# A change to a kernel

A Trainium2 kernel in raw Bass for eight cores. Each change is traced through the code before it is run; then its result is given, and at the end why.

## The inputs

From the reference program:

~~~python
D_MODEL = 1024
BATCH = 1
SEQ = 1024
DEPTH = 1
CHUNK = 64
Q_BLOCK = 128
HEAD_DIM = 64
NORM_EPS = 1e-6
DA_HEADS = 4
DA_QK_WIDTH = DA_HEADS * 2 * HEAD_DIM
DA_V_WIDTH = DA_HEADS * 2 * HEAD_DIM
SW_HEADS = 8
SW_KV_HEADS = 2
SW_WINDOW = 128
SW_PREV_CHUNKS = SW_WINDOW // CHUNK - 1
SW_Q_WIDTH = SW_HEADS * HEAD_DIM
SW_KV_WIDTH = SW_KV_HEADS * HEAD_DIM
SSM_INNER = D_MODEL
SSM_HEAD_DIM = 64
SSM_HEADS = SSM_INNER // SSM_HEAD_DIM
SSM_GROUPS = 2
SSM_STATE = 128
SSM_CONV = 4
SSM_CONV_DIM = SSM_INNER + 2 * SSM_GROUPS * SSM_STATE
MLP_HIDDEN = 4 * D_MODEL
N_BRANCHES = 3
IN_SPLITS = (DA_QK_WIDTH, DA_QK_WIDTH, DA_V_WIDTH,
             SW_Q_WIDTH, SW_KV_WIDTH, SW_KV_WIDTH,
             SSM_INNER, SSM_CONV_DIM, SSM_HEADS,
             N_BRANCHES * D_MODEL)
D_IN_PROJ = sum(IN_SPLITS)
BRANCH_WIDTHS = (DA_V_WIDTH, SW_Q_WIDTH, SSM_INNER)
BRANCH_IN = sum(BRANCH_WIDTHS)
N_ALIBI_HEADS = SW_HEADS + DA_HEADS
SW_SLOPES = ALIBI_SLOPES[:SW_HEADS]
~~~

The reference program's inputs, by name, type and shape, before any split over the cores:

~~~text
x: float32 [1, 1024, 1024]
c: float32 [1, 1024]
ada_w: float32 [1, 1024, 6144]
ada_b: float32 [1, 6144]
norm_mix_g: float32 [1, 1024]
w_in: float32 [1, 1024, 7952]
da_lambda_q1: float32 [1, 64]
da_lambda_k1: float32 [1, 64]
da_lambda_q2: float32 [1, 64]
da_lambda_k2: float32 [1, 64]
da_subln_g: float32 [1, 128]
sw_sinks: float32 [1, 8]
ssm_conv_w: float32 [1, 4, 1536]
ssm_conv_b: float32 [1, 1536]
ssm_dt_bias: float32 [1, 16]
ssm_A_log: float32 [1, 16]
ssm_D: float32 [1, 16]
ssm_norm_g: float32 [1, 1024]
w_branch: float32 [1, 2048, 1024]
w_out: float32 [1, 1024, 1024]
norm_mlp_g: float32 [1, 1024]
w_mlp1: float32 [1, 1024, 4096]
w_mlp2: float32 [1, 4096, 1024]
final_norm_g: float32 [1024]
~~~

## The kernel

This version passes the check below. Parts that the changes do not touch are left out, as marked.

~~~python
from contextlib import ExitStack
import numpy as np
import concourse.bass as bass
from concourse import mybir
F32 = mybir.dt.float32
F32R = mybir.dt.float32r
ALU = mybir.AluOpType
ACT = mybir.ActivationFunctionType
AX = mybir.AxisListType
CORES = 8
P = 128
T = 1024
D = 1024
KT = D // P
NB = T // P
OWN = T - P
HALF = 512
EPS = 1e-6
HD = 64
DA_HEADS = 4
# ... lines 21 to 25 left out
TAPS = 4
LAM_INIT = 0.8 - 0.6 * 1.0
DA_OUT = 1.0 - LAM_INIT
SCALE = HD ** -0.5
NEG = -1.0e30
CW = P + TAPS
# ... lines 32 to 52 left out
UNITS = [u for _, us in JOB_UNITS for u in us]
_at = UNITS.index("out00")
UNITS[_at:_at + 8] = [f"out{h}{2 * part + i}" for part in range(2) for h in range(2) for i in range(2)]
UNIT = {u: n for n, u in enumerate(UNITS)}
UNITS_OF = {name: [UNIT[u] for u in us] for name, us in JOB_UNITS}
LAST_UNIT = {}
for _j, _name in enumerate(JOBS):
    LAST_UNIT[_name] = max([UNIT[u] for _, us in JOB_UNITS[:_j + 1] for u in us])
N_UNITS = len(UNITS)
RAW = 4
MORE_RAW = 6
RAW_STAGES = [(0, RAW), ((UNIT["gate_a00"] + RAW) // RAW * RAW, RAW + 3)]
RAW_STAGES.append((RAW_STAGES[1][0] + 2 * RAW_STAGES[1][1], RAW + MORE_RAW))
RAW_SLOT, RAW_LOAD = [], []
for _n in range(N_UNITS):
    _from, _count = [stage for stage in RAW_STAGES if stage[0] <= _n][-1]
    RAW_SLOT.append((_n - _from) % _count)
    RAW_LOAD.append(RAW_SLOT.count(RAW_SLOT[-1]))
SPLIT = 5
WHOLE = [UNIT[u] for name, us in JOB_UNITS if name in ("branch_a0", "branch_a1") for u in us]
SPLIT_UNITS = [n for n in range(N_UNITS) if n not in WHOLE]
SPLIT_COUNT = [sum(m not in WHOLE for m in range(n + 1)) for n in range(N_UNITS)]
ADA_SUMS = [(s, h) for s in range(2, 6) for h in range(2)]
ADA_PIECES = 4
ADA_RING = 4
MIX_PIECES = 2 * KT
MIX_BUFFERS = 8
# ... lines 80 to 93 stand in the diff
_c = {True: 0, False: 0}
for _n in range(N_UNITS):
    _c[lo_on_pool(_n)] += _n not in WHOLE
    LO_COUNT.append(_c[lo_on_pool(_n)])
C_GMIX, C_GMLP, C_GSSM = 0, 8, 16
# ... lines 99 to 110 left out
K_ID, K_TRI, K_LOW, K_SUM, K_ALL = 0, P, 2 * P, 3 * P, 3 * P + HEADS
CHANNEL_TILES = 16
class Steps:
    def __init__(self, eng, sem):
        self.eng, self.sem, self.k = eng, sem, 0
    def mark(self, ins):
        ins.then_inc(self.sem, 1)
        self.k += 1
    def settle(self):
        self.eng.wait_ge(self.sem, self.k)
def build(nc, x_in, x_own_in, mix_in, ada_in, w_in, dt_in, par_in, con_in, da_tab, sw_tab, lam_in, fin_in, out):
    with ExitStack() as ctx:
        def sb(name, shape, dt=F32):
            return ctx.enter_context(nc.sbuf_tensor(name, shape, dt))
        h_hi = sb("h_hi", [P, KT, T], F32R)
        h_lo = sb("h_lo", [P, KT, T], F32R)
# ... lines 127 to 129 left out
        area = sb("area", [P, 8, T])
        ring = sb("ring", [P, ADA_RING, T])
        gates = sb("gates", [P, 3, T])
        maps = sb("maps", [P, 3, T])
# ... lines 134 to 136 left out
        bias = sb("bias", [P, T])
# ... lines 138 to 143 left out
        ones = sb("ones", [P, P])
        eps = sb("eps", [P, 1])
        dt_shift = sb("dt_shift", [P, 1])
        mod = sb("mod", [P, MODS])
        a_mix = sb("a_mix", [P, KT])
        a_mlp = sb("a_mlp", [P, KT])
# ... lines 150 to 155 left out
        mxp = sb("mxp", [P, 4])
# ... lines 157 to 159 left out
        sums = sb("sums", [P, 8])
        id_ = con[:, K_ID:K_ID + P]
# ... lines 162 to 167 left out
        dtm = maps[:, 2, :].rearrange("p (n x) -> p n x", n=8)
        ssm_state = bias
        a_tiles = bias[:, 0:HALF]
        tok, xd, btok = (2, 3), (4, 5), (6, 7)
        raw_units = [raw[:, n] for n in range(RAW)] + [area[:, 0], area[:, 1], area[:, 2], swb[:], maps[:, 0], maps[:, 1]]
        residual_rows, gate_mix_rows, gate_mlp_rows = area[:, 6, :], area[:, 7, :], ybuf[:]
# ... lines 174 to 179 stand in the diff
        st0, ms = st[:, 0:HALF], st[:, HALF:T]
        mix_columns = ms[:, 3 * P:3 * P + 2 * KT]
        mod_columns = ms[:, 2 * P:2 * P + MODS]
        rstd = tr[:]
        x1_rstd = st[:, 0:P]
        square_sums = acc[1][:].rearrange("p (c x) -> p c x", c=NB)
        squares = [maps[:, 0], maps[:, 1], xtok[:]]
        partial_sums = [maps[:, 2], gates[:, 2]]
        w_dt = ybuf[:, HALF:HALF + 2 * KT * HEADS].rearrange("p (k h) -> p k h", k=KT)
        dt_shift_sum = st[:, HALF - 1:HALF]
        mix_buffers = [swb[:], bias[:], gates[:, 0], gates[:, 1]] + [ring[:, n] for n in range(ADA_RING)]
        S = {}
        for name in """par_in id_in con_in lam_in wdt_in x_in0 x_in1 x_in2 x_in3 x_in4 x_in5 x_in6 x_in7
            mix_in0 mix_in1 mix_in2 mix_in3 mix_in4 mix_in5 mix_in6 mix_in7 raw_in0 raw_in1 raw_in2 raw_in3
            raw_in4 raw_in5 raw_in6 raw_in7 raw_in8 raw_in9
            ada_in0 ada_in1 ada_in2 ada_in3 sw_tab_in da_tab_in x_own_in fin_in out_saved
            hi_ready lo_pool lo_dve unit_done v_done turn_done acc_free0 acc_free1
            dve_own ready lam_dots lam_exps sq_ready sq_used sq_sum sq_fed root_ready root_inverted root_spread x_scaled root_loaded
# ... lines 198 to 200 left out
            csb_ready l_masked l_exp m_ready g_ready ydiag_done yoff_done y_part y_gated y_sq y_root y_ready mod_rest
# ... lines 202 to 205 left out
            x1_ready x1_sq x1_ms x1_root x1_turned x2_scaled x2_hi x2_lo rows_spread rows_taken
            hid_ready hid_turned hid_hi hid_lo f_ready f_sq f_ms f_root f_gained f_inverted f_out f_out_act""".split():
            S[name] = ctx.enter_context(nc.semaphore(name))
        x_in_s = [S[f"x_in{n}"] for n in range(KT)]
        mix_s = [S[f"mix_in{n}"] for n in range(MIX_BUFFERS)]
        raw_s = [S[f"raw_in{n}"] for n in range(RAW + MORE_RAW)]
        ada_s = [S[f"ada_in{n}"] for n in range(ADA_RING)]
        acc_free = [S["acc_free0"], S["acc_free1"]]
        def raw_before(n):
            return next((m for m in range(n - 1, -1, -1) if RAW_SLOT[m] == RAW_SLOT[n]), None)
        def split_slot(n):
            return (SPLIT_COUNT[n] - 1) % SPLIT
        def raw_unit(n):
            return raw_units[RAW_SLOT[n]]
        def raw_loaded(n):
            return raw_s[RAW_SLOT[n]], 16 * RAW_LOAD[n]
        def lo_ready(n):
            return (S["lo_pool"] if lo_on_pool(n) else S["lo_dve"]), LO_COUNT[n]
        def job_done(name):
            if name in ("v0", "v2"):
                return S["v_done"], int(name[1]) // 2 + 1
            if UNITS_OF[name]:
                return S["unit_done"], LAST_UNIT[name] + 1
            return S["turn_done"], 1 + sum(not UNITS_OF[j] and j[0] != "v" for j in JOBS[:JOB[name]])
        def freed(name):
            return acc_free[JOB[name] % 2], JOB[name] // 2 + 1
        def result(name):
            return acc[JOB[name] % 2]
# ... lines 234 to 239 left out
        def x1_tile(ap, k):
            return ap[:, k, 3 * P:4 * P]
# ... lines 242 to 245 left out
        def _(sp):
# ... lines 247 to 250 left out
            def ada_piece(p):
                slot = p % ADA_RING
                if p < ADA_RING:
                    sp.wait_ge(S["mix_fed"], MIX_PIECES - ADA_RING + p + 1)
                elif slot == ADA_PIECES - 1:
                    sp.wait_ge(S["ada_cols"], p // ADA_PIECES)
                else:
                    sp.wait_ge(S["ada_step"], p - ADA_RING + 2)
                sp.dma_start(ring[:, slot, :], ada_in[p]).then_inc(ada_s[slot], 16)
            def x_tiles(ks):
                for k in ks:
# ... lines 262 to 271 left out
                    weights(q // 4)
                if q == 7:
                    sp.dma_start(con[:, P:K_ALL], con_in[:, P:K_ALL]).then_inc(S["con_in"], 16)
                    sp.dma_start(ybuf[:, HALF:HALF + 2 * KT * HEADS], dt_in).then_inc(S["wdt_in"], 16)
# ... lines 276 to 283 stand in the diff
                elif raw_before(n) is not None:
                    sp.wait_ge(*lo_ready(raw_before(n)))
                else:
                    sp.wait_ge(*((S["scored"], 2), (S["scored"], 4), (S["scored"], 6), (S["pv_done"], 2),
                                 (S["da_turned"], 2), (S["da_turned"], 3))[RAW_SLOT[n] - RAW])
                sp.dma_start(raw_unit(n), w_in[n]).then_inc(raw_loaded(n)[0], 16)
                if n == UNIT["z10"]:
                    sp.wait_ge(S["x_scaled"], 2 * KT)
                    sp.dma_start(maps[:, 0:2, :].rearrange("p a t -> p (a t)"), sw_tab).then_inc(S["sw_tab_in"], 16)
                for _ in range(due.get(n, 0)):
                    ada_piece(piece)
                    piece += 1
# ... lines 296 to 299 left out
        def _(pool):
            def lo(n):
                pool.wait_ge(S["hi_ready"], SPLIT_COUNT[n])
                pool.tensor_tensor(w_lo[:, split_slot(n)], raw_unit(n), w_hi[:, split_slot(n)].bitcast(F32), ALU.subtract
                                   ).then_inc(S["lo_pool"], 1)
# ... lines 305 to 308 left out
        def _(pe):
# ... lines 310 to 312 left out
            def buffer_free(name):
                if JOB[name] >= 2:
                    pe.wait_ge(*freed(JOBS[JOB[name] - 2]))
# ... lines 316 to 358 left out
            def ada_columns(n, dst):
                pe.wait_ge(S["ada_sum"], ADA_PIECES * (n + 1))
# ... lines 361 to 386 left out
            def square_round(i, src):
                for c in range(NB):
                    if c % 4 == 0:
                        pe.wait_ge(*((S["sq_used"], 3 + i) if i < 2 else (S["sq_sum"], 1 + c // 4)))
                    mm = pe.matmul(square_sums[:, c], src[:, c * P:(c + 1) * P], ones[:], start=i == 0 and c % 4 == 0,
# ... lines 392 to 398 left out
            pe.wait_ge(S["root_inverted"], 1)
            pe.wait_ge(S["id_in"], 16)
            for c in range(NB):
                mm = pe.matmul(tr[:, c * P:(c + 1) * P], rms[:, 2, c:c + 1].to_broadcast([P, P]), id_, start=True, stop=True)
                if c % 4 == 3:
# ... lines 404 to 409 stand in the diff
            def turn(i):
                pe.wait_ge(*freed(f"conv{i}"))
                if i:
                    pe.wait_ge(S["tok_ready"], i)
                for c in range(NB):
                    mm = pe.transpose(tr[:, c * P:(c + 1) * P], area[:, i % 2, c * P:(c + 1) * P], id_)
                mm.then_inc(S["turned"], 1)
            def state(i):
# ... lines 418 to 424 left out
                for c in range(NB - 1):
                    blk = slice(c * P, (c + 1) * P)
                    mm = pe.matmul(st[:, (i % 4) * P:(i % 4 + 1) * P], area[:, btok[g], blk], area[:, xd[i % 2], blk],
# ... lines 428 to 558 left out
            pe.wait_ge(*freed("swq"))
            pe.wait_ge(*freed("swkv"))
# ... lines 561 to 566 left out
            pe.wait_ge(*freed("q"))
# ... lines 568 to 584 left out
            def sw_scores(r):
                pe.wait_ge(*freed("turn_swqk"))
# ... lines 587 to 611 left out
            def da_scores(h):
                pe.wait_ge(*freed("turn_q"))
                pe.wait_ge(*freed(f"k{h}"))
# ... lines 615 to 627 left out
            def values(j):
                name, first = f"v{j}", j % 2 == 0
                units = UNITS_OF["v1" if j < 2 else "v3"]
                buffer_free(name)
                for c in range(2):
                    blk = slice((2 * j + c) * P, (2 * j + c + 1) * P)
# ... lines 634 to 651 left out
            def da_turn(h):
                pe.wait_ge(S["weighted"], h + 1)
                pe.wait_ge(S["biased"], 2 * DA_HEADS if h else 2 * DA_HEADS - 2)
# ... lines 655 to 659 left out
            def da_attend(h):
                pe.wait_ge(S["da_turned_sb"], h + 1)
                pe.wait_ge(S["biased"], 2 * DA_HEADS - 1)
                pe.wait_ge(*freed("v2"))
                pe.wait_ge(*freed("v3"))
# ... lines 665 to 670 left out
            def both(hi, lo, count):
                pe.wait_ge(S[hi], count)
                pe.wait_ge(S[lo], count)
# ... lines 674 to 677 left out
            pe.wait_ge(S["mod_rest"], 1)
# ... lines 679 to 708 left out
            pe.wait_ge(*freed("turn_y"))
# ... lines 710 to 713 left out
            pe.wait_ge(*freed("turn_sw"))
            rows_job("branch_b0", o_tile, 4)
# ... lines 716 to 718 left out
            pe.wait_ge(*freed("turn_da"))
# ... lines 720 to 730 left out
            rows_job("out0", merged_tile, 0, merged_ready, range(0, 2))
            merged_turn(1)
            rows_job("out1", merged_tile, 0, merged_ready, range(0, 2))
            rows_job("out0", merged_tile, 0, merged_ready, range(2, 4))
            rows_job("out1", merged_tile, 0, merged_ready, range(2, 4))
            def last_gate_rows(ks):
                for k in ks:
                    mm = pe.matmul(tr[:, k * P:(k + 1) * P], mod[:, 40 + k:41 + k].to_broadcast([P, P]), id_, start=True, stop=True)
                return mm
            buffer_free("turn_x1")
            for j in range(KT):
                pe.wait_ge(S["x1_ready"], j // 4 + 1)
                mm = pe.transpose(result("turn_x1")[:, j * P:(j + 1) * P], residual_rows[:, j * P:(j + 1) * P], id_)
                if j % 4 == 3:
                    mm.then_inc(S["x1_turned"], 1)
                if j == 3:
                    pe.wait_ge(S["merged_lo"], 2)
                    last_gate_rows(range(0, 5))
            pe.wait_ge(S["root_inverted"], 2)
            pe.wait_ge(S["o_clipped"], 2)
# ... lines 751 to 757 stand in the diff
                    pe.wait_ge(S["hid_hi"], j - 1)
                    pe.wait_ge(S["hid_lo"], j - 1)
                elif j == 0:
                    pe.wait_ge(S["rows_taken"], 1)
                for i in range(4):
                    at = (j % 2) * HALF + i * P
                    mm = pe.transpose(tr[:, at:at + P], ring[:, 0, at:at + P], id_)
                mm.then_inc(S["hid_turned"], 1)
            for j in range(8):
                rows_job(f"up{j}", x1_tile, 0, x1_ready if j == 0 else None)
# ... lines 768 to 777 left out
        def _(act):
            split = [0]
            def hi(n):
                act.wait_ge(*raw_loaded(n))
                if SPLIT_COUNT[n] > SPLIT:
                    act.wait_ge(S["unit_done"], SPLIT_UNITS[SPLIT_COUNT[n] - SPLIT - 1] + 1)
                act.activation(w_hi[:, split_slot(n)], raw_unit(n), ACT.Copy).then_inc(S["hi_ready"], 1)
            def hi_to(name, done=None):
                stop = LAST_UNIT[name] + 1 if done is None else UNITS_OF[name][0] + done
                while split[0] < min(stop + SPLIT - 1, N_UNITS):
                    if split[0] not in WHOLE:
                        hi(split[0])
                    split[0] += 1
            def take(name, dst, width, func):
                hi_to(name)
                act.wait_ge(*job_done(name))
                act.activation(dst, result(name)[:, 0:width], func).then_inc(freed(name)[0], 1)
            def root(dst, src, width, signal):
                act.activation(dst, src, ACT.Sqrt, bias=eps[:, 0:1], scale=1.0 / width).then_inc(signal, 1)
            act.wait_ge(S["ready"], 2)
            act.activation(sums[:, 0:1], eps[:, 0:1], ACT.Sqrt).then_inc(S["root_loaded"], 1)
            def root_of_sum(dst, second, squared, first_ready, signal):
                act.wait_ge(*squared)
                act.wait_ge(*first_ready)
                act.activation(dst, second, ACT.Sqrt, bias=sums[:, 2:3], scale=1.0 / D).then_inc(signal, 1)
# ... lines 803 to 808 left out
            def mix_taken(j):
# ... lines 810 to 812 left out
                act.activation(xtok[:, (j % 4) * 2 * P:(j % 4 + 1) * 2 * P], st[:, (j % 2) * 2 * P:(j % 2 + 1) * 2 * P], ACT.Copy
                               ).then_inc(S["mix_rows"], 1)
            def next_hi():
                hi(split[0])
                split[0] += 1
# ... lines 818 to 820 left out
            next_hi()
            def window_hi(k):
                for n in range(2):
                    half = slice(n * HALF, (n + 1) * HALF)
                    act.wait_ge(S["x_scaled"], 2 * k + n + 1)
                    act.activation(h_hi[:, k, half], area[:, k, half], ACT.Identity, bias=mod[:, k:k + 1]
                                   ).then_inc(S["h_hi_ready"], 1)
# ... lines 828 to 837 stand in the diff
            def conv_par(i, n):
                at = C_CONV + i * (TAPS + 1) + n
                return par[:, at:at + 1]
            def tap(i):
                name = f"conv{i}"
                if i:
                    hi_to(name)
# ... lines 845 to 851 left out
                act.activation(area[:, i % 2, :], result(name)[:], ACT.Identity, bias=conv_par(i, 4), scale=conv_par(i, 3)
                               ).then_inc(S["tap_done"], 1)
            def silu(i):
                act.wait_ge(S["turned"], i + 1)
                if i < GROUPS:
                    act.activation(area[:, btok[i], :], tr[:], ACT.Silu).then_inc(S["tok_ready"], 1)
                else:
# ... lines 859 to 862 left out
                    act.activation(xtok[:, j * P:(j + 1) * P], tr[:, OWN:T], ACT.Silu).then_inc(S["tok_ready"], 1)
            def own_b(g):
                act.wait_ge(*freed(f"conv{g}"))
                act.activation(b_own[:, g * P:(g + 1) * P], area[:, g, OWN:T], ACT.Silu).then_inc(S["b_own_ready"], 1)
            def save_state(g):
                act.wait_ge(S["state_done"], 4 * g + 4)
                act.activation(ssm_state[:, g * HALF:(g + 1) * HALF], st0, ACT.Copy).then_inc(S["state_saved"], 1)
# ... lines 870 to 872 left out
            act.activation(dt_shift[:], dt_shift_sum, ACT.Copy).then_inc(S["dt_shift_taken"], 1)
            act.wait_ge(S["dt_shift_taken"], 1)
            act.activation(area[:, 4, :], tr[:], ACT.Identity, bias=dt_shift[:, 0:1]).then_inc(S["dt_saved"], 1)
# ... lines 876 to 887 left out
            act.activation(dtm[:, 6, 0:HEADS], st[:, 2 * P:2 * P + HEADS], ACT.Exp).then_inc(S["cs_exps"], 1)
# ... lines 889 to 905 left out
            for g in range(GROUPS):
                act.activation(c_own[:, g * P:(g + 1) * P], result("C")[:, g * CW + TAPS:(g + 1) * CW], ACT.Identity,
                               bias=conv_par(10 + g, 4), scale=conv_par(10 + g, 3)).then_inc(S["c_tapped"], 1)
# ... lines 909 to 912 left out
            act.wait_ge(*freed("C"))
# ... lines 914 to 923 left out
            act.activation(blocks_of(swb[:, HALF + 2 * P:T]), rows[:, :, P:2 * P], ACT.Copy).then_inc(freed("swkv")[0], 1)
# ... lines 925 to 934 left out
            take("turn_swqk", swb[:, 0:HALF + 2 * P], HALF + 2 * P, ACT.Copy)
            take("k0", area[:, 0, :], T, ACT.Copy)
            decay_within(1)
            take("turn_q", qda[:], HALF, ACT.Copy)
# ... lines 939 to 941 left out
            take("k1", area[:, 1, :], T, ACT.Copy)
            gate("c", 1)
            take("k2", area[:, 2, :], T, ACT.Copy)
            gate("b", 0)
            hi_to("k3")
            act.wait_ge(S["y_gated"], 2)
            for g in range(GROUPS):
                cols = slice(g * HALF, (g + 1) * HALF)
# ... lines 950 to 956 stand in the diff
                for i in range(4):
                    s = 4 * r + i
                    p = maps[:, r, i * 2 * P:(i + 1) * 2 * P]
                    act.activation(p, p, ACT.Exp, bias=swm[:, 1, s:s + 1], scale=SCALE, accum_out=swm[:, 3, s:s + 1])
                act.activation(swm[:, 4, 4 * r:4 * r + 4], swm[:, 2, 4 * r:4 * r + 4], ACT.Exp).then_inc(S["sw_exped"], 1)
            def sw_piece(r):
                act.wait_ge(S["sw_turned"], r + 1)
                act.activation(area[:, 6 + r, :], tr[:], ACT.Copy).then_inc(S["sw_turned_sb"], 1)
            def turned_y():
                act.wait_ge(*job_done("turn_y"))
                for j in range(8):
                    act.activation(o_tile(h_hi, 8 + j), result("turn_y")[:, j * P:(j + 1) * P], ACT.Identity,
                                   scale=par[:, C_GSSM + j:C_GSSM + j + 1]).then_inc(S["o_hi_c"], 1)
            def turned_sw():
                act.wait_ge(*job_done("turn_sw"))
                act.activation(h_hi[:, 2:4, 0:2 * P], result("turn_sw")[:, 0:HALF].rearrange("p (a c) -> p a c", a=2), ACT.Copy
                               ).then_inc(S["o_hi_b"], 1)
            def da_exp(h):
                for m in range(2):
                    act.wait_ge(S["negmax"], 2 * h + m + 1)
# ... lines 977 to 990 stand in the diff
            turned_y()
            values(1)
            sw_piece(1)
            act.wait_ge(S["sw_out"], 2)
            act.activation(swb[:, 0:HALF], st0, ACT.Copy).then_inc(S["sw_copied"], 1)
# ... lines 996 to 1002 left out
            hi_to("gate_a0", 2)
            turned_map(0)
            hi_to("gate_a0")
            da_exp(3)
            hi_to("gate_a1", 2)
# ... lines 1008 to 1013 left out
            act.activation(sums[:, 0:1], eps[:, 0:1], ACT.Sqrt).then_inc(S["root_loaded"], 1)
# ... lines 1015 to 1017 left out
            act.activation(bias[:, 0:HALF], xtok[:, 0:HALF], ACT.Square).then_inc(S["o_sq"], 1)
            act.activation(bias[:, HALF:T], xtok[:, HALF:T], ACT.Square, scale=2.0 ** -30).then_inc(S["o_sq"], 1)
            hi_to("branch_c0")
            hi_to("branch_c1", 2)
            act.wait_ge(S["o_root"], 1)
            root(rms[:, 1, 0:DA_HEADS], rms[:, 0, 0:DA_HEADS], P, S["o_rooted"])
            hi_to("branch_c1")
            act.dma_start(residual_rows, x_own_in).then_inc(S["x_own_in"], 16)
            hi_to("branch_b0", 1)
            act.wait_ge(*job_done("turn_da"))
            act.activation(a_tiles, result("turn_da")[:, 0:HALF], ACT.Identity, scale=a_da[:, 0:1]
                           ).then_inc(freed("turn_da")[0], 1)
            hi_to("branch_a1")
            four = lambda ap: ap.rearrange("p (a c) -> p a c", a=4)
            for h in range(2):
                tiles, cols = slice(4 * h, 4 * h + 4), slice(h * HALF, (h + 1) * HALF)
                act.wait_ge(S["merged_turned"], h + 1)
                act.activation(h_hi[:, tiles, 2 * P:3 * P], four(tr[:, cols]), ACT.Copy).then_inc(S["merged_hi"], 1)
                if h == 0:
                    take("rows_mix", gate_mix_rows, T, ACT.Copy)
# ... lines 1038 to 1061 stand in the diff
                act.wait_ge(S["hid_turned"], j + 1)
                act.activation(h_hi[:, j, HALF:T], tr[:, (j % 2) * HALF:(j % 2 + 1) * HALF], ACT.Copy).then_inc(S["hid_hi"], 1)
            for j in range(8):
                take(f"up{j}", ring[:, 0, (j % 2) * HALF:(j % 2 + 1) * HALF], HALF, ACT.Relu)
                if j:
                    hidden_hi(j - 1)
            hi_to("down0", 4)
            hidden_hi(7)
            hi_to("down0")
            hi_to("down1")
            act.wait_ge(S["root_loaded"], 2)
            for h in range(2):
                cols = slice(h * HALF, (h + 1) * HALF)
                act.wait_ge(S["f_ready"], h + 1)
                act.activation(bias[:, cols], residual_rows[:, cols], ACT.Square, accum_out=sums[:, h:h + 1]).then_inc(S["f_sq"], 1)
            root_of_sum(sums[:, 3:4], sums[:, 1:2], (S["f_sq"], 2), (S["f_ms"], 1), S["f_root"])
            act.wait_ge(S["f_inverted"], 1)
            first = area[:, 3, 0:HALF]
            act.activation(first, first, ACT.Identity, scale=sums[:, 4:5]).then_inc(S["f_out_act"], 1)
            act.wait_ge(S["f_out_act"], 1)
            act.dma_start(out[:, 0:HALF], first).then_inc(S["out_saved"], 16)
        @block.vector
        def _(dve):
            own = Steps(dve, S["dve_own"])
            tt, stt, ts = dve.tensor_tensor, dve.scalar_tensor_tensor, dve.tensor_scalar
# ... lines 1087 to 1089 left out
            def lo(n):
                dve.wait_ge(S["hi_ready"], SPLIT_COUNT[n])
                tt(w_lo[:, split_slot(n)], raw_unit(n), w_hi[:, split_slot(n)].bitcast(F32), ALU.subtract
                   ).then_inc(S["lo_dve"], 1)
            def lo_to(name, done=None):
                stop = min((LAST_UNIT[name] + 1 if done is None else UNITS_OF[name][0] + done) + SPLIT - 1, N_UNITS)
                for n in range(split[0], stop):
                    if not lo_on_pool(n) and n not in WHOLE:
                        lo(n)
                split[0] = max(split[0], stop)
            dve.memset(ones[:], 1.0).then_inc(S["ready"], 1)
            dve.memset(eps[:], EPS).then_inc(S["ready"], 1)
            def sum_squares(out, parts, tiles, half=slice(0, T), signal="sq_used"):
                dve.wait_ge(S["sq_ready"], tiles)
                return tt(out[:, half], parts[0][:, half], parts[1][:, half], ALU.add).then_inc(S[signal], 1)
# ... lines 1105 to 1115 left out
            dve.reciprocal(rms[:, 2, :], rms[:, 1, :]).then_inc(S["root_inverted"], 1)
# ... lines 1117 to 1120 left out
            def ada_sum(piece, loaded, i, before, start=0):
                first, second = piece[:, 0:HALF], piece[:, HALF:T]
                dve.wait_ge(*loaded)
                if i == start:
                    ts(first, first, c_sb[:, 2 * i:2 * i + 1], None, ALU.mult).then_inc(S["ada_step"], 1)
                else:
                    dve.wait_ge(S["ada_sum"], summed[0])
                    stt(out=first, in0=first, scalar=c_sb[:, 2 * i:2 * i + 1], in1=before[:, HALF:T],
                        op0=ALU.mult, op1=ALU.add).then_inc(S["ada_step"], 1)
# ... lines 1130 to 1133 left out
            def ada_piece(p):
                slot = p % ADA_RING
                ada_sum(ring[:, slot], (ada_s[slot], 16 * (p // ADA_RING) + 16), p % ADA_PIECES, ring[:, (p - 1) % ADA_RING])
            piece = [0]
            def ada_after(name):
                for _ in range(ADA_AFTER[name]):
                    ada_piece(piece[0])
                    piece[0] += 1
            def mix_gain(j):
                tiles = lambda ap: ap.rearrange("p (a b) -> p a b", a=2)[:, :, j:j + 1]
                dve.wait_ge(S["mix_cols"], j + 1)
                tt(tiles(mod[:, 0:2 * KT]), tiles(mix_columns), tiles(par[:, C_ADAB:C_ADAB + 2 * KT]), ALU.add
                   ).then_inc(S["mix_taken"], 1)
                dve.wait_ge(S["mix_taken"], j + 1)
                stt(out=a_mix[:, j:j + 1], in0=mod[:, KT + j:KT + j + 1], scalar=1.0, in1=par[:, C_GMIX + j:C_GMIX + j + 1],
                    op0=ALU.add, op1=ALU.mult).then_inc(S["mix_gain"], 1)
            def x_scaled(k):
                dve.wait_ge(S["mix_gain"], k + 1)
                for n in range(2):
                    half = slice(n * HALF, (n + 1) * HALF)
                    dve.wait_ge(S["root_spread"], n + 1)
                    stt(out=area[:, k, half], in0=area[:, k, half], scalar=a_mix[:, k:k + 1], in1=rstd[:, half],
                        op0=ALU.mult, op1=ALU.mult).then_inc(S["x_scaled"], 1)
            def h_low(k):
                for n in range(2):
                    half = slice(n * HALF, (n + 1) * HALF)
                    dve.wait_ge(S["h_hi_ready"], 2 * k + n + 1)
# ... lines 1161 to 1171 stand in the diff
                return par[:, at:at + 1]
            def conv(i):
                name = f"conv{i}"
                psum, dst = result(name), area[:, i % 2, :]
                dve.wait_ge(*job_done(name))
                edge = of(psum[:, 0:OWN], P)[:, :, P - TAPS + 1:P]
                tt(edge, edge, valid[:, 0:NB - 1].unsqueeze(2).to_broadcast([P, NB - 1, TAPS - 1]), ALU.mult
                   ).then_inc(S["edge_done"], 1)
                dve.wait_ge(S["tap_done"], i + 1)
                for s in range(1, TAPS):
                    step = stt(out=dst[:, s:T], in0=psum[:, 0:T - s], scalar=conv_par(i, TAPS - 1 - s), in1=dst[:, s:T],
                               op0=ALU.mult, op1=ALU.add)
                    if s < TAPS - 1:
                        own.mark(step)
                        own.settle()
                step.then_inc(freed(name)[0], 1)
            def dt_x(j):
# ... lines 1189 to 1193 left out
                tt(heads(area[:, xd[j % 2], 0:OWN]), heads(area[:, tok[j % 2], 0:OWN]),
                   weight.unsqueeze(3).to_broadcast([P, NB - 1, 2, HD]), ALU.mult).then_inc(S["xd_ready"], 1)
# ... lines 1196 to 1200 left out
            for q in range(2):
                v = ybuf[:, 2 * q * HD:2 * (q + 1) * HD]
                dve.tensor_tensor_reduce(ybuf[:, (4 + q) * HD:(5 + q) * HD], v[:, 0:HD], v[:, HD:2 * HD], 1.0, 0.0,
                                         ALU.mult, ALU.add, lam[:, q:q + 1]).then_inc(S["lam_dots"], 1)
# ... lines 1205 to 1222 left out
            own.settle()
            own.mark(tt(s2, s_, s_, ALU.mult))
            own.settle()
            own.mark(ts(q_, s2, 1.0 / 15, None, ALU.mult))
            for odd in (13, 11, 9, 7, 5, 3):
                own.settle()
                own.mark(stt(out=q_, in0=q_, scalar=1.0 / odd, in1=s2, op0=ALU.add, op1=ALU.mult))
            own.settle()
            own.mark(stt(out=q_, in0=q_, scalar=1.0, in1=s_, op0=ALU.add, op1=ALU.mult))
            own.mark(ts(dtm[:, 3, :], dtm[:, 3, :], 0.0, None, ALU.max))
            own.settle()
            own.mark(stt(out=q_, in0=q_, scalar=2.0, in1=dtm[:, 3, :], op0=ALU.mult, op1=ALU.add))
            own.settle()
            dt_ = dtm[:, 4, :]
            own.mark(tt(heads(dt_), heads(q_), valid.unsqueeze(2).to_broadcast([P, NB, HEADS]), ALU.mult))
            own.settle()
# ... lines 1239 to 1251 stand in the diff
            conv(5)
            dt_x(2)
            ada_after("conv5")
            dt_x(3)
            conv(6)
            ada_after("conv6")
            conv(7)
            dt_x(4)
            ada_after("conv7")
            dve.wait_ge(*job_done("C"))
            c_psum = of(result("C")[:, 0:GROUPS * CW], CW)
            edge = c_psum[:, :, 0:TAPS]
            tt(edge, edge, valid[:, NB - 2:NB - 1].unsqueeze(2).to_broadcast([P, GROUPS, TAPS]), ALU.mult
               ).then_inc(S["edge_done"], 1)
            dve.wait_ge(S["c_tapped"], GROUPS)
            for s in range(1, TAPS):
                for g in range(GROUPS):
                    dst = c_own[:, g * P:(g + 1) * P]
                    step = stt(out=dst, in0=c_psum[:, g, TAPS - s:CW - s], scalar=conv_par(10 + g, TAPS - 1 - s), in1=dst,
# ... lines 1271 to 1275 left out
            step.then_inc(freed("C")[0], 1)
# ... lines 1277 to 1297 left out
            def weigh_decays(g):
                dve.wait_ge(S["l_exp"], g + 1)
                dve.wait_ge(S["g_ready"], 1)
                tt(of(area[:, 4 + g, :], P), of(area[:, 4 + g, :], P),
                   ms[:, g * P:(g + 1) * P].unsqueeze(1).to_broadcast([P, GH, P]), ALU.mult).then_inc(S["m_ready"], 1)
            def gather_y(g):
                cols = slice(g * HALF, (g + 1) * HALF)
# ... lines 1305 to 1310 left out
                tt(y, y, tr[:, cols], ALU.add).then_inc(S["y_part"], 1)
# ... lines 1312 to 1314 left out
                tt(ybuf[:, cols], ybuf[:, cols], y, ALU.mult).then_inc(S["y_gated"], 1)
# ... lines 1316 to 1335 left out
            for g in range(GROUPS):
                cols = slice(g * HALF, (g + 1) * HALF)
                ts(ybuf[:, cols], ybuf[:, cols], sums[:, 4 + g:5 + g], None, ALU.mult).then_inc(S["y_ready"], 1)
            def sw_soften(r):
# ... lines 1340 to 1342 left out
                tt(maps[:, r, :], (tr, st)[r][:], maps[:, r, :], ALU.add).then_inc(S["sw_biased"], 1)
# ... lines 1344 to 1349 left out
                tt(swm[:, 2, now], swm[:, 1, now], negsink[:, now], ALU.subtract).then_inc(S["sw_negmax"], 1)
            def sw_weigh(r):
# ... lines 1352 to 1358 left out
                tt(p, p, swm[:, 5, now].unsqueeze(2).to_broadcast([P, 4, 2 * P]), ALU.mult).then_inc(S["sw_weighted"], 1)
            lo_to("k3")
            dve.wait_ge(S["ada_cols"], len(ADA_SUMS))
            tt(mod[:, 2 * KT:MODS], mod_columns[:, 2 * KT:MODS], par[:, C_ADAB + 2 * KT:C_ADAB + MODS], ALU.add
               ).then_inc(S["mod_rest"], 1)
            dve.wait_ge(S["mod_rest"], 1)
# ... lines 1365 to 1369 left out
            def turned_y():
                for j in range(8):
                    dve.wait_ge(S["o_hi_c"], 4 * (j // 4) + 4)
                    step = stt(out=o_tile(h_lo, 8 + j), in0=result("turn_y")[:, j * P:(j + 1) * P],
                               scalar=par[:, C_GSSM + j:C_GSSM + j + 1], in1=o_tile(h_hi, 8 + j).bitcast(F32),
                               op0=ALU.mult, op1=ALU.subtract)
                step.then_inc(freed("turn_y")[0], 1)
            pairs = lambda ap: ap.rearrange("p (a c) -> p a c", a=2)
            def turned_sw():
                dve.wait_ge(S["o_hi_b"], 1)
                tt(h_lo[:, 2:4, 0:2 * P], pairs(result("turn_sw")[:, 0:HALF]), h_hi[:, 2:4, 0:2 * P].bitcast(F32), ALU.subtract
                   ).then_inc(freed("turn_sw")[0], 1)
            def da_bias(h, m):
# ... lines 1383 to 1389 stand in the diff
            def da_biases(h):
                dve.wait_ge(S["da_tab_in"], 16 * h + 16)
                da_bias(h, 0)
                da_bias(h, 1)
            def da_weigh(h, biased=False):
                if not biased:
                    da_biases(h)
                dve.wait_ge(S["exped"], 2 * h + 2)
                own.mark(dve.reciprocal(rc[:], sm[:]))
                own.settle()
                own.mark(ts(xtok[:], xtok[:], rc[:, 1:2], lam[:, 5:6], ALU.mult, ALU.mult))
                own.settle()
                stt(out=softmax_map[h], in0=softmax_map[h], scalar=rc[:, 0:1], in1=xtok[:], op0=ALU.mult, op1=ALU.add
                    ).then_inc(S["weighted"], 1)
                dve.wait_ge(S["weighted"], h + 1)
            def gated(b, h):
# ... lines 1406 to 1412 stand in the diff
                dve.wait_ge(*freed(name))
                if b != "c":
                    step = tt(merged, branch_gate["c"][:, cols] if b == "b" else merged, gate, ALU.add)
                    if b == "a":
                        step.then_inc(S["merged"], 1)
                    else:
                        own.mark(step)
                        own.settle()
            turned_y()
            lo_to("v1")
            lo_to("gate_b1")
# ... lines 1424 to 1426 left out
            lo_to("v3")
            da_weigh(2)
            lo_to("gate_a0", 1)
# ... lines 1430 to 1435 left out
            dve.wait_ge(S["pv_done"], DA_HEADS)
            ts(tight, st0, 2.0 ** 60, -2.0 ** 60, ALU.min, ALU.max).then_inc(S["o_clipped"], 1)
            ts(wide, st0, 2.0 ** 70, -2.0 ** 70, ALU.min, ALU.max).then_inc(S["o_clipped"], 1)
# ... lines 1439 to 1455 left out
            tt(s1, few, sq2, ALU.add).then_inc(S["o_root"], 1)
# ... lines 1457 to 1464 left out
            tt(of(tight, P), of(wide, P), fac.unsqueeze(2).to_broadcast([P, DA_HEADS, P]), ALU.mult).then_inc(S["o_ready"], 1)
# ... lines 1466 to 1472 left out
            for h in range(2):
                tiles, cols = slice(4 * h, 4 * h + 4), slice(h * HALF, (h + 1) * HALF)
                dve.wait_ge(S["merged_hi"], h + 1)
                tt(h_lo[:, tiles, 2 * P:3 * P], four(tr[:, cols]), h_hi[:, tiles, 2 * P:3 * P].bitcast(F32), ALU.subtract
                   ).then_inc(S["merged_lo"], 1)
                if h == 0:
                    lo_to("branch_a1")
            def residual(name, h, gate_rows, spare, signal):
                cols = slice(h * HALF, (h + 1) * HALF)
                dve.wait_ge(*job_done(name))
                tt(spare[:, cols], result(name)[:, 0:HALF], gate_rows[:, cols], ALU.mult).then_inc(freed(name)[0], 1)
                dve.wait_ge(*freed(name))
                tt(residual_rows[:, cols], residual_rows[:, cols], spare[:, cols], ALU.add).then_inc(signal, 1)
            dve.wait_ge(*freed("rows_mix"))
            dve.wait_ge(S["x_own_in"], 16)
            def first_mean(sum_, squared, signal):
                dve.wait_ge(squared, 1)
# ... lines 1490 to 1528 stand in the diff
                   ).then_inc(S["hid_lo"], 1)
            for j in range(8):
                name, cols = f"up{j}", slice((j % 2) * HALF, (j % 2 + 1) * HALF)
                lo_to(name)
                dve.wait_ge(*freed(name))
                tt(ring[:, 0, cols], ring[:, 0, cols], ring[:, 0, cols], ALU.mult).then_inc(S["hid_ready"], 1)
                if j:
                    hidden_lo(j - 1)
            lo_to("down0", 4)
            hidden_lo(7)
            dve.wait_ge(S["rows_taken"], 1)
            lo_to("down0")
            residual("down0", 0, gate_mlp_rows, maps[:, 2, :], S["f_ready"])
            lo_to("down1")
            first_mean(sums[:, 0:1], S["f_sq"], S["f_ms"])
            dve.wait_ge(S["fin_in"], 16)
            dve.wait_ge(S["f_ready"], 1)
            tt(area[:, 3, 0:HALF], residual_rows[:, 0:HALF], ring[:, 1, 0:HALF], ALU.mult).then_inc(S["f_gained"], 1)
# ... lines 1547 to 1549 left out
            dve.reciprocal(sums[:, 4:5], sums[:, 3:4]).then_inc(S["f_inverted"], 1)
# ... lines 1551 to 1561 left out
def shape_constants(core):
# ... lines 1563 to 1570 left out
    first = (CORES - 1 - core) * P
# ... lines 1572 to 1585 left out
def kernel(**inputs):
# ... lines 1587 to 1589 left out
    cols = lambda v: v.reshape(-1, P).T
# ... lines 1591 to 1642 left out
    maps = []
    for core in range(CORES):
        con, da_tab, sw_tab, valid = shape_constants(core)
# ... lines 1646 to 1662 left out
~~~

## The check

Each version is built for the chip and then run in the instruction-level simulator with its race detector on. The run must end, and the outputs must be finite and agree with the reference within bounds. A version can fail by a data race, a semaphore race, a deadlock, NaN or inf, wrong values, a read of memory that it has not written, or a refusal by the build. The simulator fills memory that was never written with NaN and refuses most reads of bytes that still belong to an earlier tile. The race detector takes semaphore waits and drains, with what follows from them, as order. Queue order serves between TensorE's matmuls and transposes, except in the row-tile case below; on another engine it does not order a compute instruction's write after an earlier compute instruction's read, whatever the distance. It also counts as data races, when nothing orders them, two engines on one PSUM bank and 32-partition quadrant, reads included; two matmuls from different row tiles of one tiling mode into one bank and quadrant; and two Pool instructions in which different Q7 cores both read or both write the same 16 partitions, the cores being counted from each operand's start partition. A wait on an engine's compute instruction covers its earlier compute instructions. Most reads of SBUF or PSUM bytes last written under another tensor's name are refused, padding included.

## Change 1, to the kernel above

~~~diff
--- before.py
+++ after.py
@@ -80,14 +80,15 @@
 MIX_GROUPS = 4
 CONV_LAG = 2
 LOOK = 2
-ADA_AFTER = {"conv3": 4, "conv4": 4, "conv5": 3, "conv6": 3, "conv7": 2, "C": 3, "conv8": 3, "conv9": 2,
+ADA_FIRST = 4
+ADA_AFTER = {"conv2": 2, "conv3": 2, "conv4": 4, "conv5": 4, "conv6": 3, "conv7": 2, "C": 3, "conv8": 2, "conv9": 2,
              "k0": 2, "gate_c0": 2, "k1": 2, "gate_c1": 2}
 MODS = 6 * KT
 DVE_UNITS = ("swkv1", "q1", "q3")
 def lo_on_pool(n):
     if n < 2 or UNITS[n] in DVE_UNITS:
         return False
-    if n >= UNIT["branch_c00"]:
+    if n >= UNIT["gate_a00"]:
         return False
     return n < UNIT["gate_c00"] or n % 3 == 0
 LO_COUNT = []
@@ -174,6 +175,7 @@
         softmax_map = [ring[:, 0], maps[:, 0], maps[:, 1], maps[:, 2]]
         branch_gate = {"c": gates[:, 0], "b": gates[:, 1], "a": gates[:, 2]}
         maps_turned = [ybuf, swb, bias, xtok]
+        bias_tables = [bias[:], ring[:, 1], bias[:], ring[:, 1]]
         acc = [ctx.enter_context(nc.psum_tensor(f"acc{i}", [P, T], F32)) for i in range(2)]
         tr = ctx.enter_context(nc.psum_tensor("tr", [P, T], F32))
         st = ctx.enter_context(nc.psum_tensor("st", [P, T], F32))
@@ -276,8 +278,10 @@
             weights(2)
             weights(3)
             sp.dma_start(ybuf[:, 0:4 * HD], lam_in).then_inc(S["lam_in"], 16)
-            piece = 0
-            due = {LAST_UNIT[name] + RAW + SPLIT - 1: count for name, count in ADA_AFTER.items()}
+            for piece in range(ADA_FIRST):
+                ada_piece(piece)
+            piece = ADA_FIRST
+            due = {LAST_UNIT[name] + RAW + SPLIT - 1: count for name, count in ADA_AFTER.items() if name not in ("conv2", "conv3")}
             for n in range(RAW, N_UNITS):
                 if raw_before(n) in WHOLE:
                     sp.wait_ge(S["unit_done"], raw_before(n) + 1)
@@ -404,6 +408,9 @@
                     mm.then_inc(S["root_spread"], 1)
             mix_turn(0)
             mix_rows(1)
+            buffer_free("conv1")
+            pe.matmul(result("conv1")[:, 0:HALF].rearrange("p (a c) -> p a c", c=P), id_, ones[:].unsqueeze(1).to_broadcast([P, 4, P]),
+                      start=True, stop=True)
             mix_turn(1)
             def window_ready(k):
                 pe.wait_ge(S["h_low"], 2 * k + 2)
@@ -751,7 +758,7 @@
             pe.matmul(x1_rstd, sums[:, 5:6].to_broadcast([P, P]), id_, start=True, stop=True).then_inc(S["root_spread"], 1)
             last_gate_rows(range(5, KT)).then_inc(S["rows_spread"], 1)
             def x1_ready(k):
-                pe.wait_ge(S["x2_lo"], k // 2 + 1)
+                pe.wait_ge(S["x2_lo"], k + 1)
             def hidden_turn(j):
                 pe.wait_ge(S["hid_ready"], j + 1)
                 if j >= 2:
@@ -828,10 +835,9 @@
             window_hi(0)
             mix_taken(1)
             window_hi(1)
+            next_hi()
             for k in range(2, KT):
                 mix_taken(k)
-                if k == 2:
-                    next_hi()
                 window_hi(k)
             next_hi()
             next_hi()
@@ -950,7 +956,7 @@
                 act.activation(area[:, 6, cols], ybuf[:, cols], ACT.Square, accum_out=sums[:, g:g + 1]).then_inc(S["y_sq"], 1)
             act.wait_ge(S["y_sq"], GROUPS)
             root(sums[:, 2:4], sums[:, 0:2], HALF, S["y_root"])
-            act.dma_start(bias[:], da_tab[0]).then_inc(S["da_tab_in"], 16)
+            act.dma_start(bias_tables[0], da_tab[0]).then_inc(S["da_tab_in"], 16)
             take("k3", area[:, 3, :], T, ACT.Copy)
             def sw_exp(r):
                 act.wait_ge(S["sw_negmax"], r + 1)
@@ -977,14 +983,16 @@
                     p = softmax_map[h] if m == 0 else xtok[:]
                     col = 2 * (h % 2) + m
                     act.activation(p, p, ACT.Exp, bias=mx[:, col:col + 1], accum_out=sm[:, m:m + 1]).then_inc(S["exped"], 1)
-                if h + 1 < DA_HEADS:
-                    act.dma_start(bias[:], da_tab[h + 1]).then_inc(S["da_tab_in"], 16)
+                if h + 2 < DA_HEADS:
+                    act.dma_start(bias_tables[h + 2], da_tab[h + 2]).then_inc(S["da_tab_in"], 16)
             def values(j):
                 take(f"v{j}", area[:, 4 + j, :], T, ACT.Copy)
             def turned_map(h):
                 act.wait_ge(S["da_turned"], h + 1)
                 act.activation(maps_turned[h][:], tr[:], ACT.Copy).then_inc(S["da_turned_sb"], 1)
             sw_exp(0)
+            act.wait_ge(S["mod_rest"], 1)
+            act.dma_start(bias_tables[1], da_tab[1]).then_inc(S["da_tab_in"], 16)
             sw_exp(1)
             values(0)
             sw_piece(0)
@@ -1038,24 +1046,31 @@
                     hi_to("out0", 1)
             act.wait_ge(S["merged"], 2)
             act.dma_start(ring[:, 1, :], fin_in).then_inc(S["fin_in"], 16)
-            for h in range(2):
+            def x1_square(h):
                 cols = slice(h * HALF, (h + 1) * HALF)
-                hi_to("out0", 6 + h)
                 act.wait_ge(S["x1_ready"], h + 1)
                 act.activation(bias[:, cols], residual_rows[:, cols], ACT.Square, accum_out=sums[:, 6 + h:7 + h]).then_inc(S["x1_sq"], 1)
+            def x1_scaled(ks):
+                for k in ks:
+                    blk = slice(k * P, (k + 1) * P)
+                    step = act.activation(area[:, 5, blk], result("turn_x1")[:, blk], ACT.Copy, scale=a_mlp[:, k:k + 1])
+                return step
+            hi_to("out0", 6)
+            x1_square(0)
+            act.wait_ge(S["x1_turned"], 1)
+            x1_scaled(range(0, 4)).then_inc(S["x1_turned"], 1)
+            x1_square(1)
             root_of_sum(sums[:, 3:4], sums[:, 7:8], (S["x1_sq"], 2), (S["x1_ms"], 1), S["x1_root"])
-            act.wait_ge(S["x1_turned"], 2)
-            for k in range(4, KT):
-                blk = slice(k * P, (k + 1) * P)
-                step = act.activation(area[:, 5, blk], result("turn_x1")[:, blk], ACT.Copy, scale=a_mlp[:, k:k + 1])
-            step.then_inc(freed("turn_x1")[0], 1)
+            act.wait_ge(S["x1_turned"], 3)
+            x1_scaled(range(6, KT)).then_inc(freed("turn_x1")[0], 1)
             for k in range(KT):
                 if k == 4:
+                    hi_to("out0", 7)
+                if k == 6:
                     hi_to("out1")
-                act.wait_ge(S["x2_scaled"], k // 2 + 1)
-                step = act.activation(x1_tile(h_hi, k), area[:, 5, k * P:(k + 1) * P], ACT.Identity, bias=mod[:, 24 + k:25 + k])
-                if k % 2:
-                    step.then_inc(S["x2_hi"], 1)
+                act.wait_ge(S["x2_scaled"], (1, 2, 3, 3, 4, 4, 5, 5)[k])
+                act.activation(x1_tile(h_hi, k), area[:, 5, k * P:(k + 1) * P], ACT.Identity, bias=mod[:, 24 + k:25 + k]
+                               ).then_inc(S["x2_hi"], 1)
             act.wait_ge(S["rows_spread"], 1)
             act.activation(gate_mlp_rows, tr[:], ACT.Copy).then_inc(S["rows_taken"], 1)
             def hidden_hi(j):
@@ -1161,11 +1176,13 @@
                     stt(out=h_lo[:, k, half], in0=area[:, k, half], scalar=mod[:, k:k + 1], in1=h_hi[:, k, half].bitcast(F32),
                         op0=ALU.add, op1=ALU.subtract).then_inc(S["h_low"], 1)
             for k in range(KT):
+                if k == 0:
+                    lo(0)
                 mix_gain(k)
                 x_scaled(k)
-                if k in (0, CONV_LAG):
-                    lo(k // CONV_LAG)
                 h_low(k)
+                if k == CONV_LAG - 1:
+                    lo(1)
             split[0] = 2
             def conv_par(i, n):
                 at = C_CONV + i * (TAPS + 1) + n
@@ -1239,13 +1256,14 @@
             stt(out=heads(dtm[:, 0, :]), in0=heads(dt_), scalar=-1.0, in1=exp_a[:].unsqueeze(1).to_broadcast([P, NB, HEADS]),
                 op0=ALU.mult, op1=ALU.mult).then_inc(S["dt_ready"], 1)
             conv(2)
+            ada_after("conv2")
             conv(3)
+            ada_after("conv3")
             dve.wait_ge(S["cs_exps"], 1)
             own.mark(tt(dtm[:, 5, 0:last], dtm[:, 5, 0:last], dtm[:, 4, 0:last], ALU.mult))
             ts(dtm[:, 6, HEADS:2 * HEADS], st[:, 2 * P:2 * P + HEADS], -1.0, None, ALU.mult).then_inc(S["decay_ready"], 1)
             own.settle()
             dt_x(0)
-            ada_after("conv3")
             conv(4)
             dt_x(1)
             ada_after("conv4")
@@ -1383,7 +1401,7 @@
                 col = 2 * (h % 2) + m
                 p = softmax_map[h] if m == 0 else xtok[:]
                 dve.wait_ge(S["scored"], 2 * h + m + 1)
-                dve.tensor_tensor_reduce(p, (st, tr)[m][:], bias[:], SCALE, NEG, ALU.add, ALU.max, mxp[:, col:col + 1]
+                dve.tensor_tensor_reduce(p, (st, tr)[m][:], bias_tables[h], SCALE, NEG, ALU.add, ALU.max, mxp[:, col:col + 1]
                                          ).then_inc(S["biased"], 1)
                 dve.wait_ge(S["biased"], 2 * h + m + 1)
                 ts(mx[:, col:col + 1], mxp[:, col:col + 1], -1.0, None, ALU.mult).then_inc(S["negmax"], 1)
@@ -1406,7 +1424,7 @@
                 name, cols = f"branch_{b}{h}", slice(h * HALF, (h + 1) * HALF)
                 gate = branch_gate[b][:, cols]
                 merged = area[:, 3, cols]
-                if b != "c":
+                if b != "c" and name != "branch_b0":
                     lo_to(name, len(UNITS_OF[name]) - 1)
                 dve.wait_ge(*job_done(name))
                 tt(gate, result(name)[:, 0:HALF], gate, ALU.mult).then_inc(freed(name)[0], 1)
@@ -1490,39 +1508,42 @@
                 ts(sums[:, 2:3], sum_, 1.0 / D, EPS, ALU.mult, ALU.add).then_inc(signal, 1)
             lo_to("out0", 5)
             residual("out0", 0, gate_mix_rows, maps[:, 2, :], S["x1_ready"])
+            residual("out1", 1, gate_mix_rows, maps[:, 2, :], S["x1_ready"])
+            first_mean(sums[:, 6:7], S["x1_sq"], S["x1_ms"])
             lo_to("out0", 6)
-            first_mean(sums[:, 6:7], S["x1_sq"], S["x1_ms"])
-            residual("out1", 1, gate_mix_rows, maps[:, 2, :], S["x1_ready"])
-            dve.wait_ge(S["x1_turned"], 1)
-            for k in range(4):
+            dve.wait_ge(S["x1_root"], 1)
+            dve.reciprocal(sums[:, 5:6], sums[:, 3:4]).then_inc(S["root_inverted"], 1)
+            dve.wait_ge(S["x1_turned"], 3)
+            for k in (4, 5):
                 blk = slice(k * P, (k + 1) * P)
                 step = ts(area[:, 5, blk], result("turn_x1")[:, blk], a_mlp[:, k:k + 1], None, ALU.mult)
             own.mark(step)
-            dve.wait_ge(S["x1_root"], 1)
-            dve.reciprocal(sums[:, 5:6], sums[:, 3:4]).then_inc(S["root_inverted"], 1)
-            def x2_scaled(n):
-                if n < 2:
-                    own.settle()
-                else:
-                    dve.wait_ge(*freed("turn_x1"))
-                dve.wait_ge(S["root_spread"], 3)
-                cols = area[:, 5, n * 2 * P:(n + 1) * 2 * P]
-                tt(pairs(cols), pairs(cols), x1_rstd.unsqueeze(1).to_broadcast([P, 2, P]), ALU.mult).then_inc(S["x2_scaled"], 1)
-            def x2_lo(n):
-                dve.wait_ge(S["x2_hi"], n + 1)
-                for k in (2 * n, 2 * n + 1):
-                    step = stt(out=x1_tile(h_lo, k), in0=area[:, 5, k * P:(k + 1) * P], scalar=mod[:, 24 + k:25 + k],
-                               in1=x1_tile(h_hi, k).bitcast(F32), op0=ALU.add, op1=ALU.subtract)
-                step.then_inc(S["x2_lo"], 1)
-            x2_scaled(0)
-            x2_scaled(1)
+            def x2_scaled(first, count):
+                cols = area[:, 5, first * P:(first + count) * P]
+                tt(cols.rearrange("p (a c) -> p a c", c=P), cols.rearrange("p (a c) -> p a c", c=P),
+                   x1_rstd.unsqueeze(1).to_broadcast([P, count, P]), ALU.mult).then_inc(S["x2_scaled"], 1)
+            def x2_lo(k):
+                dve.wait_ge(S["x2_hi"], k + 1)
+                stt(out=x1_tile(h_lo, k), in0=area[:, 5, k * P:(k + 1) * P], scalar=mod[:, 24 + k:25 + k],
+                    in1=x1_tile(h_hi, k).bitcast(F32), op0=ALU.add, op1=ALU.subtract).then_inc(S["x2_lo"], 1)
+            dve.wait_ge(S["root_spread"], 3)
+            x2_scaled(0, 1)
+            x2_scaled(1, 1)
             x2_lo(0)
-            x2_scaled(2)
             x2_lo(1)
-            x2_scaled(3)
-            lo_to("out1")
+            x2_scaled(2, 2)
             x2_lo(2)
             x2_lo(3)
+            own.settle()
+            x2_scaled(4, 2)
+            lo_to("out0", 7)
+            x2_lo(4)
+            x2_lo(5)
+            dve.wait_ge(*freed("turn_x1"))
+            x2_scaled(6, 2)
+            lo_to("out1")
+            x2_lo(6)
+            x2_lo(7)
             def hidden_lo(j):
                 dve.wait_ge(S["hid_hi"], j + 1)
                 tt(h_lo[:, j, HALF:T], tr[:, (j % 2) * HALF:(j % 2 + 1) * HALF], h_hi[:, j, HALF:T].bitcast(F32), ALU.subtract
~~~

### Trace

1. Hunks in order.
 - `ADA_FIRST`, `ADA_AFTER`: when ada pieces are loaded and summed (`ring`, `ada_in*`, `ada_step`).
 - `lo_on_pool`: units from `gate_a00` go to DVE (`lo_pool`, `lo_dve`).
 - `bias_tables`: da tables alternate between `bias` and `ring[:, 1]`.
 - SP: four ada pieces come before the weight loop.
 - PE: an extra matmul into `result("conv1")`. `x1_ready(k)` counts single tiles.
 - ACT: `next_hi` is earlier. `da_tab[1]` is loaded after `mod_rest`, later tables two heads ahead (`da_tab_in`). The x1 tail is split 0-3 and 6-7 (`x1_turned`, `x2_hi`).
 - DVE: `lo(0)`/`lo(1)` move, ada sums move, `bias_tables[h]` is read, one `lo_to` is skipped, the x1 tail is reordered.

2. Do ada counts agree? The new table is 2+2+4+4+3+2+3+2+2+2+2+2+2 = 32 pieces, which is 8 sums of 4. SP loads 4 first and 28 by `due`. After conv3 DVE has used 4, and conv4 needs pieces 4-7, whose loads are due at conv4. Pieces 0-3 wait `mix_fed` 13 to 16. Piece 4 waits `ada_step` 2 and piece 7 waits `ada_cols` 1. The PE places for the columns are left out. No mismatch is visible.

3. The lo split: `LO_COUNT` is built from the same function that SP and DVE use. DVE's `lo_to` covers the units not on Pool from unit 2 on, those in `WHOLE` apart. Removing it for `branch_b0` relies on the look-ahead: for c1, `lo_to(name, len - 1)` reaches three units past c1's end. The job list is left out, so exact names cannot be checked; nothing printed shows a cycle.

4. The extra matmul: `id_` and `ones` are F32 in SBUF, and the output is 512 columns, one bank. The earlier wait `root_inverted` 1 precedes it. The `square_sums` reads were finished before the reciprocal. Later conv1 writes are also TensorE, so queue order serves. Legal.

5. The early `next_hi`: DVE's `lo(0)` needs `hi_ready` 1, from ACT's first `next_hi`, before any window. `lo(1)` needs 2, given after `window_hi(1)`, which needs `x_scaled(1)`; DVE issues that before `h_low(1)` and `lo(1)`. No cycle.

6. The table bytes: is `ring[:, 1]` free for `da_tab[1]`? ACT waits `mod_rest` 1, which follows `ada_cols` 8, so the ada ring is finished. `da_tab[3]` overwrites it in `da_exp(1)` after `negmax` 4, which follows both biased reads of head 1. `da_tab[2]` overwrites `bias` after `negmax` 2, after head 0's reads. The bytes are ordered.

7. The table semaphore. All four DMAs increment `da_tab_in` by 16. DVE waits `dve.wait_ge(S["da_tab_in"], 16 * h + 16)`. Formerly table h+1 was issued only after `negmax` 2h+2, hence after DVE had passed the wait for table h, so one DMA was in flight. Now `da_tab[0]` is issued before `take("k3", ...)`, and `da_tab[1]` after `sw_exp(0)` and `act.wait_ge(S["mod_rest"], 1)`. Does anything between prove table 0 landed? `mod_rest` comes from a DVE add after `ada_cols`; `sw_negmax` comes from window scores. Neither waits on `da_tab_in` in a printed line, and `da_biases` is defined and called later in DVE's stream.
 So both DMAs may be in flight while DVE waits for 16. Each gives sixteen +1 steps, and the sum can reach 16 with, say, 10 from table 0 and 6 from table 1. The Trainium skill's DMA page states exactly this: completion is not FIFO per issuing engine, and two DMAs in flight on one semaphore let a wait pass before the first has landed. Middle trip: `da_tab[2]` is issued after `negmax` 2, with table 1 possibly unfinished, and the wait for 32 has the same ambiguity. Last trip: table 3 is issued after `negmax` 4, which follows the 32 wait, while table 2 may still be in flight before the wait for 48. The wait for 64 is the full total and is sound. This is a wait that different increments can meet, on the first three heads.

8. `x1_turned` now has PE twice and ACT once. ACT's wait for 1 can only be met by PE's first increment, since ACT's own comes later on its queue. Waits for 3 need all three. This one is sound.

9. PSUM in the x1 tail. `acc` is [P, 1024] F32, 4 KiB, two banks; tiles 0-3 lie in the first and 4-7 in the second. ACT reads 0-3 after PE's first half while PE writes the second bank: distinct. Then ACT does `act.wait_ge(S["x1_turned"], 3)` and reads tiles 6-7, columns 768-1023. DVE does `dve.wait_ge(S["x1_turned"], 3)` and reads tiles 4-5, columns 512-767. Both are in the second bank on all quadrants. ACT's `freed("turn_x1")` is waited on by DVE only after `x2_lo(5)`; ACT waits on DVE's `x2_scaled` only after its own reads. Nothing orders the two reads. The PSUM page says read against read on one bank and quadrant collides, so this is a bank conflict too. The old code kept ACT on 4-7 and DVE on 0-3.

10. The rest of the tail: `x2_scaled` is called with counts 1, 1, 2, 2, 2, giving 5, and ACT's tuple (1,2,3,3,4,4,5,5) matches. Tiles 4-5 are settled before scaling, and tiles 6-7 wait for `freed("turn_x1")`. PE's `x1_ready(k)` needs `x2_lo` k+1, up to 8, and eight are given. `hi_to("out0", 6)` reaches past all eight out units with look-ahead. No hang.

11. Two faults stand. The `da_tab_in` ambiguity lies in attention, well before the x1 bank conflict at the end, and both follow from missing order rather than timing. The earlier one should be reported first: a semaphore race on `da_tab_in`. The main alternative is the bank conflict in step 9, should DMAs of one queue be treated as ordered.

Verdict before the run: it fails with a semaphore race (chance of passing: 4 in 100).

### Result

The version failed with a semaphore race.

~~~text
SemaphoreRace: DVE (I-4928) waits for semaphore $136 da_tab_in >= 16, which can be met by Activation (I-3882) (incremented it to 16) and also by Activation (I-3892) (incremented it to 32): on hardware the wait may pass after either.
~~~

## Trying a fix

Step 7 found it: I-3882 is the load of `da_tab[0]`, I-3892 that of `da_tab[1]`, and DVE's wait for 16 on `da_tab_in` can count either. Each buffer needs its own count; `ada_s[1]`, finished at 128, serves `ring[:, 1]`. Step 9's bank conflict is mended too.

~~~diff
--- before.py
+++ after.py
@@ -213,4 +213,6 @@
         raw_s = [S[f"raw_in{n}"] for n in range(RAW + MORE_RAW)]
         ada_s = [S[f"ada_in{n}"] for n in range(ADA_RING)]
+        ring_total = 16 * (len(ADA_SUMS) * ADA_PIECES // ADA_RING)
+        table_loads = [(S["da_tab_in"], 16), (ada_s[1], ring_total + 16), (S["da_tab_in"], 32), (ada_s[1], ring_total + 32)]
         acc_free = [S["acc_free0"], S["acc_free1"]]
         def raw_before(n):
@@ -985,5 +987,5 @@
                     act.activation(p, p, ACT.Exp, bias=mx[:, col:col + 1], accum_out=sm[:, m:m + 1]).then_inc(S["exped"], 1)
                 if h + 2 < DA_HEADS:
-                    act.dma_start(bias_tables[h + 2], da_tab[h + 2]).then_inc(S["da_tab_in"], 16)
+                    act.dma_start(bias_tables[h + 2], da_tab[h + 2]).then_inc(table_loads[h + 2][0], 16)
             def values(j):
                 take(f"v{j}", area[:, 4 + j, :], T, ACT.Copy)
@@ -993,5 +995,5 @@
             sw_exp(0)
             act.wait_ge(S["mod_rest"], 1)
-            act.dma_start(bias_tables[1], da_tab[1]).then_inc(S["da_tab_in"], 16)
+            act.dma_start(bias_tables[1], da_tab[1]).then_inc(table_loads[1][0], 16)
             sw_exp(1)
             values(0)
@@ -1062,5 +1064,5 @@
             x1_square(1)
             root_of_sum(sums[:, 3:4], sums[:, 7:8], (S["x1_sq"], 2), (S["x1_ms"], 1), S["x1_root"])
-            act.wait_ge(S["x1_turned"], 3)
+            act.wait_ge(S["x1_turned"], 4)
             x1_scaled(range(6, KT)).then_inc(freed("turn_x1")[0], 1)
             for k in range(KT):
@@ -1407,5 +1409,5 @@
                 ts(mx[:, col:col + 1], mxp[:, col:col + 1], -1.0, None, ALU.mult).then_inc(S["negmax"], 1)
             def da_biases(h):
-                dve.wait_ge(S["da_tab_in"], 16 * h + 16)
+                dve.wait_ge(*table_loads[h])
                 da_bias(h, 0)
                 da_bias(h, 1)
@@ -1518,5 +1520,5 @@
                 blk = slice(k * P, (k + 1) * P)
                 step = ts(area[:, 5, blk], result("turn_x1")[:, blk], a_mlp[:, k:k + 1], None, ALU.mult)
-            own.mark(step)
+            step.then_inc(S["x1_turned"], 1)
             def x2_scaled(first, count):
                 cols = area[:, 5, first * P:(first + count) * P]
@@ -1535,5 +1537,5 @@
             x2_lo(2)
             x2_lo(3)
-            own.settle()
+            dve.wait_ge(S["x1_turned"], 4)
             x2_scaled(4, 2)
             lo_to("out0", 7)
~~~

Tables 0 and 2 now count 16 and 32 on `da_tab_in`, tables 1 and 3 count 144 and 160 on `ada_s[1]`; each later load on a semaphore follows DVE's earlier wait through `mod_rest` or `negmax`. In the tail ACT reads tiles 6-7 only after DVE's fourth `x1_turned`, which needs nothing ACT issues later. The risks are a left-out use of these semaphores, SP and Activation DMAs sharing one, or a further hidden fault; a pass is more likely than not. Chance of passing: 77 in 100.

The patched version passed the check.

The run confirms that both edits together pass; neither was tested alone, and the patched version was not run on a chip. The patch cures the semaphore race: the early load of `da_tab[1]` and its own buffer stay. In the x1 tail ACT now reads tiles 6-7 after DVE has read tiles 4-5, so that overlap is given up. That no left-out line uses `ada_s[1]` otherwise was a guess the run did not contradict.

## Why change 1 failed

A running count names one DMA only while each load on that semaphore is issued after something that proves the load before it complete: here the counting wait itself, or another that follows the same increments. In the kernel before the change ACT issued table h+1 in `da_exp(h)` after both waits on `negmax`, which DVE gives only after its wait for table h.

A chip could be harmed too: the Trainium skill's DMA page says increments of two loads in flight on one semaphore can fill the count before the first has landed, so DVE could read a stale `bias`.

The trace in hindsight. Step 7 decided it, with the pair, the values 16 and 32 and the missing order.

Step 9's bank conflict follows from the printed code, but the failing run did not report it, and the patched version mended it together with the race, so it was not tested alone.

Step 3 is false in saying that for c1 `lo_to(name, len - 1)` reaches three units past c1's end: that call stands under `if b != "c" and name != "branch_b0":`, so it is never made for c1. Which call covers the units of `branch_b0` rests on left-out lines. Step 2's column waits rested partly on left-out lines.

To carry over. When a change starts a second DMA earlier on a semaphore that another engine waits on by running count, check that some wait proves the first DMA complete before the second is issued; otherwise the lower count can be met by either.
